# One transformer layer with hybrid attention, gated MLP and per-layer embedding gate

A Trainium2 kernel in Tile, and a series of changes to it. Each change is traced through the code, then its result is given.

The kernel runs one layer on a 1024-token, 1024-wide activation, splitting many of its fp32 operands into a high and a low part so that `mm3` can form a product from three matmuls. After the attention heads come the output projection, 22 gate/up `Unit` blocks and a down projection of 77 `steps`; the last two use seven block products with operands built from sums and differences. Hidden blocks are spilled to DRAM by DMAs from the GpSimd queue and reloaded by `parts`, whose raw tiles are split on the Scalar and Vector engines. SBUF and PSUM tiles share a few tags with fixed slot counts, and generated semaphores order each write against its readers. Within a tag, tiles get slots in code order, so a slot must be freed by work that does not wait on the tile that wants it.

## The inputs

The reference program's inputs, by name, type and shape:

~~~text
x: float32 [1, 1024, 1024]
p: float32 [1, 1, 1024, 256]
positions: int32 [1, 1024]
attn_norm: float32 [1, 1024]
w_in: float32 [1, 1024, 2816]
hgrn_lb: float32 [1, 256]
hgrn_gnorm: float32 [1, 256]
attn_sinks: float32 [1, 8]
w_out: float32 [1, 1024, 1024]
ffn_norm: float32 [1, 1024]
w_gate: float32 [1, 1024, 2816]
w_up: float32 [1, 1024, 2816]
conv_w: float32 [1, 3, 2816]
conv_b: float32 [1, 2816]
w_down: float32 [1, 2816, 1024]
ple_norm: float32 [1, 1024]
w_ple_gate: float32 [1, 1024, 1024]
w_ple_proj: float32 [1, 256, 1024]
final_norm: float32 [1024]
~~~

## The kernel

This version passes the check below. Parts that the changes do not touch are left out, as marked.

~~~python
import functools
from contextlib import ExitStack
import numpy as np
import concourse.bass as bass
import concourse.tile as tile
from concourse import mybir
from concourse._compat import with_exitstack
F32 = mybir.dt.float32
F32R = mybir.dt.float32r
I32 = mybir.dt.int32
U8 = mybir.dt.uint8
AF = mybir.ActivationFunctionType
ALU = mybir.AluOpType
AX = mybir.AxisListType
PSUM = bass.MemoryType.PSUM
P = 128
T = 1024
D = 1024
KD = D // P
NC = T // P
NF = 22
EPS = 1e-6
H2 = 512
LEVELS = (1, 2, 4, 8, 16, 32, 64)
PIECES = ((0, 512), (512, 768), (768, 1024))
NJ = NF // 2
DOWN = (1, 2, 6, 5, 7, 3, 4)
FT = ["af0", "aq0", "ai0", "af1", "aq1", "ai1", "ag0", "ck0", "cq0", "cv0", "ag1", "ck1", "cq1", "cv1",
      "bk", "bv", "bq0", "bq1", "bq2", "bq3", "cg0", "cg1"]
NS = 3
LATE = ("bq1", "bq2", "bq3", "cg0", "cg1")
C_G1, C_G2, C_G3, C_G4 = 0, 8, 16, 24
C_CW, C_CB, C_GN, C_LB = 32, 32 + 66, 32 + 88, 32 + 90
N_SM = 32 + 92
TWO_PI = 2.0 * np.pi
def _parts():
    parts, rest = [], TWO_PI
    for _ in range(3):
        m, e = np.frexp(rest)
        p = np.ldexp(np.round(m * 256.0), int(e) - 8)
        parts.append(float(p))
        rest -= p
    parts.append(float(np.float32(rest)))
    return parts
PI_PARTS = _parts()
MAGIC = float(1.5 * 2**23)
PI_IN = float(np.nextafter(np.float32(np.pi), np.float32(0)))
DBG = []
@with_exitstack
def trunk(ctx: ExitStack, tc: tile.TileContext, a, out, dbg):
    nc = tc.nc
    V, S, G, TE = nc.vector, nc.scalar, nc.gpsimd, nc.tensor
    cp = ctx.enter_context(tc.tile_pool(name="const", bufs=1))
    big = ctx.enter_context(tc.tile_pool(name="big", bufs=16))
    wp = ctx.enter_context(tc.tile_pool(name="wp", bufs=2))
    ps = ctx.enter_context(tc.tile_pool(name="ps", bufs=1, space=PSUM))
    def dump(name, t):
        if name in dbg:
            nc.sync.dma_start(dbg[name], t.bitcast(F32) if t.dtype == F32R else t)
    def pg(name):
        return ps.tile([P, H2], F32, tag="g", bufs=3, name=name)
    def b1(name):
        return ps.tile([P, H2], F32, tag="b1", bufs=5, name=name)
    def half(h):
        return slice(h * H2, (h + 1) * H2)
    def chunk(c):
        return slice(c * P, (c + 1) * P)
    def split_w(raw, shape, name, e=V):
        hi = wp.tile(shape, F32R, tag="whi", bufs=2, name=f"wh_{name}")
        S.copy(hi, raw)
        lo = wp.tile(shape, F32R, tag="wlo", bufs=2, name=f"wl_{name}")
        e.tensor_tensor(out=lo, in0=raw, in1=hi.bitcast(F32), op=ALU.subtract)
        return hi, lo
    def load_w(src, nk, name, n=P, e=V):
        with tc.high_priority(offset=3000):
            raw = wp.tile([P, nk, n], F32, tag="wraw", bufs=1, name=f"wr_{name}")
            nc.sync.dma_start(raw, src)
            return split_w(raw, [P, nk, n], name, e)
    def mm3(o, wh, wl, xh, xl, first, last, on=False):
        TE.matmul(o, wh, xh, start=first, stop=False, skip_group_check=on)
        TE.matmul(o, wh, xl, start=False, stop=False, skip_group_check=on)
        TE.matmul(o, wl, xh, start=False, stop=last, skip_group_check=on)
    ident = cp.tile([P, P], F32, name="ident")
    small = cp.tile([P, N_SM], F32, name="small")
    ones = cp.tile([P, 2], F32, name="ones")
    rs1 = cp.tile([P, T], F32, tag="rs", bufs=1, name="rs1")
    G.memset(ones, 1.0)
    def col(i):
        return small[:, i:i + 1]
    def rsqrt(y, v, n, pool):
        h = pool.tile([P, n], F32, tag="rq_h", bufs=2, name="rq_h")
        t = pool.tile([P, n], F32, tag="rq_t", bufs=2, name="rq_t")
# ... lines 93 to 101 left out
    def rms_sum(acc, cols, name, rest=None):
# ... lines 103 to 109 left out
        v = cp.tile([P, 8], F32, tag="rb_v", bufs=2, name=f"rb_v{name}")
        y = cp.tile([P, 8], F32, tag="rb_y", bufs=2, name=f"rb_y{name}")
# ... lines 112 to 114 left out
    def rms_spread(y, name):
        pb = b1(f"rb_{name}")
        n = y.shape[-1]
        for c in range(n):
            TE.matmul(pb[:, chunk(c)], y[:, c:c + 1].to_broadcast([P, P]), ident, start=True, stop=True)
        return pb[:, :n * P]
    def rms_bc(acc, rs, cols, name, rest=None):
        y = rms_sum(acc, cols, name, rest)
        n = y.shape[-1]
        for c0 in range(0, n, 4):
            m = min(4, n - c0)
            pb = rms_spread(y[:, c0:c0 + m], name)
            if rs is None:
                return pb
            S.copy(rs[:, cols.start + c0 * P:cols.start + (c0 + m) * P], pb)
    att = tc.tile_pool(name="att", bufs=1)
    ap = att.__enter__()
    lmask = ap.tile([P, 8, P], U8, name="lmask")
    rmask = ap.tile([P, 4, P], F32, name="rmask")
    qdec = ap.tile([P, 2, P], F32, name="qdec")
    kdec = ap.tile([P, 4], F32, name="kdec")
    wmask = ap.tile([P, P], F32, name="wmask")
    tmask = ap.tile([P, P], F32, name="tmask")
    rope = ap.tile([P, 2], F32, name="rope")
    sink = ap.tile([P, 8], F32, name="sink")
    nsink = ap.tile([P, 8], F32, name="nsink")
    xh, xl = [], []
    acc = ap.tile([P, T], F32, tag="zq", bufs=2, name="acc1")
    first = [[(pg if n * 2 + h < 3 else b1)(f"z_{FT[n]}{h}") for h in range(2)] for n in range(NS)]
    S.copy(ones[:, 1:2], ones[:, 0:1])
    idle = ap.tile([P, H2], F32, tag="st", bufs=2, name="idle")
# ... lines 146 to 150 left out
    with tc.high_priority(offset=100000):
        xs = [ap.tile([P, T], F32, tag="zg", bufs=4, name=f"x{k}") for k in range(4)]
        xs += [ap.tile([P, T], F32, tag=t, bufs=1, name=f"x{4 + k}") for k, t in enumerate(("ob", "zo"))]
        both = ap.tile([P, 2, T], F32, tag="ob2", bufs=1, name="x67")
        xs += [both[:, k, :] for k in range(2)]
        for k in range(KD):
            x = xs[k]
            hi = big.tile([P, T], F32R, tag="big", name=f"xh{k}")
            lo = big.tile([P, T], F32R, tag="big", name=f"xl{k}")
            if k % 2 == 0:
                raw = ap.tile([P, 2, NS * P], F32, tag=("s0", "s1", "kt", "zt")[k // 2], bufs=1, name=f"wr_s{k}")
# ... lines 162 to 172 left out
            else:
                sq = ap.tile([P, T], F32, tag="zv", bufs=2, name=f"sq{k}")
# ... lines 175 to 186 left out
    lm32 = ap.tile([P, 8, P], I32, tag="zF", bufs=1, name="lm32")
# ... lines 188 to 206 left out
        def some():
            nonlocal owed
            while owed > 0:
                g = next(fill, None)
                if g is None:
                    break
                owed -= g
# ... lines 214 to 219 left out
    def scaled(dst, o):
        for h in range(2):
            V.tensor_tensor(out=dst[:, half(h)], in0=o[h], in1=rs1[:, half(h)], op=ALU.mult)
    def zt(name, tag, bufs):
        return ap.tile([P, T], F32, tag=tag, bufs=bufs, name=name)
    def plain(o, name, tag, bufs):
        t = zt(name, tag, bufs)
        scaled(t, o)
        return t
    def transposed(src, name, evac):
        for h in range(2):
            pt = b1(f"{name}{h}")
            for c in range(4):
                TE.transpose(pt[:, chunk(c)], src[:, chunk(h * 4 + c)], ident)
            evac(h, pt.rearrange("p (c d) -> p c d", c=4))
    def token_major(src, name, tag, bufs):
        t = ap.tile([P, NC, P], F32, tag=tag, bufs=bufs, name=name)
        transposed(src, "t" + name, lambda h, pt: S.copy(t[:, h * 4:h * 4 + 4, :], pt))
        return t
    def gate(o, name):
        g = plain(o, name, "zg", 4)
        for h in range(2):
            S.activation(o[h], g[:, half(h)], AF.Sigmoid)
            V.tensor_tensor(out=g[:, half(h)], in0=o[h], in1=g[:, half(h)], op=ALU.mult)
        return g
    def head_out(po, dst):
        pv = po.rearrange("p (c d) -> p c d", c=NC)
        sq = ap.tile([P, NC, 64], F32, tag="kt", bufs=1, name="hsq")
        S.square(sq, pv)
        v = ap.tile([P, NC], F32, tag="hv", bufs=2, name="hv")
        y = ap.tile([P, NC], F32, tag="hy", bufs=2, name="hy")
        V.tensor_reduce(out=v, in_=sq, axis=AX.X, op=ALU.add)
        V.tensor_scalar(out=v, in0=v, scalar1=1.0 / 64, scalar2=EPS, op0=ALU.mult, op1=ALU.add)
        rsqrt(y, v, NC, ap)
        V.tensor_tensor(out=dst.rearrange("p c (e d) -> p (c e) d", e=2), in0=pv,
                        in1=y[:, :, None].to_broadcast([P, NC, 64]), op=ALU.mult)
    def states(kt, vt, decay, name):
        st = ap.tile([P, NC, 2, 64], F32, tag="st", bufs=2, name=f"st{name}")
# ... lines 258 to 290 left out
    def split(src, gain, name, e=V, parts=1):
        hi, lo = [big.tile([P, T], F32R, tag="big", name=x + name) for x in "hl"]
# ... lines 293 to 302 left out
    def gated(zo, g, gain, name):
        def evac(h, pt):
            gv = g[:, half(h)].rearrange("p (c d) -> p c d", c=4)
            if gain is None:
                V.tensor_tensor(out=gv, in0=pt, in1=gv, op=ALU.mult)
            else:
                V.scalar_tensor_tensor(out=gv, in0=pt, scalar=gain, in1=gv, op0=ALU.mult, op1=ALU.mult)
        transposed(zo.rearrange("p c d -> p (c d)"), "g" + name, evac)
        dump("mix" + name, g)
        return g
    lbt = ap.tile([P, 2], F32, name="lbt")
    oml = ap.tile([P, 2], F32, name="oml")
# ... lines 315 to 320 left out
    def hgrn_f(j, of):
        f = zt(f"f{j}", "zf", 1)
        k = zt(f"k{j}", "zk", 2)
        scaled(f, of)
        S.activation(k, f, AF.Sigmoid, scale=-1.0)
        S.activation(f, f, AF.Sigmoid)
        V.tensor_scalar(out=k, in0=k, scalar1=oml[:, j:j + 1], scalar2=None, op0=ALU.mult)
        V.tensor_scalar(out=f, in0=f, scalar1=oml[:, j:j + 1], scalar2=lbt[:, j:j + 1], op0=ALU.mult, op1=ALU.add)
        return f, k
    def hgrn_q(j, o):
        q = ap.tile([P, 2, 2, H2], F32, tag=("qs", "ob2")[j], bufs=1, name=f"q{j}")
        for hd in range(2):
            r = slice(hd * 64, hd * 64 + 64)
            G.memset(q[r, :, 1 - hd, :], 0.0)
        for h in range(2):
            for hd in range(2):
                r = slice(hd * 64, hd * 64 + 64)
                V.tensor_tensor(out=q[r, h, hd, :], in0=o[h][r], in1=rs1[r, half(h)], op=ALU.mult)
        return q
# ... lines 340 to 342 left out
        def odd(n, x):
            return x.rearrange("p e (b two m) -> p e b two m", two=2, m=LEVELS[n])[:, :, :, 1, :]
        def diagonal(h):
            for hd in range(2):
                r = slice(hd * 64, hd * 64 + 64)
                pt = b1(f"l{j}d{h}{hd}")
                for c in range(4):
                    tk = chunk(h * 4 + c)
                    TE.matmul(pt[:, chunk(c)], k[r, tk], q[r, h, hd, chunk(c)], start=True, stop=True)
                V.tensor_tensor(out=sT[hd][:, half(h)].rearrange("p (c t) -> p c t", c=4),
                                in0=pt.rearrange("p (c t) -> p c t", c=4),
                                in1=ident[:, None, :].to_broadcast([P, 4, P]), op=ALU.mult)
# ... lines 355 to 399 left out
    cosT = ap.tile([P, T], F32, name="cosT")
    sinT = ap.tile([P, T], F32, name="sinT")
# ... lines 402 to 424 left out
    def beside(work, side):
        side = iter(side)
        for t in work:
            yield t
            next(side, None)
        for _ in side:
            pass
    def roped(o, name, tag, bufs):
        z = zt(name, tag, bufs)
        t = zt("t" + name, "ob" if name in ("ck0", "cq0") else "zf", 1)
        for h in range(2):
            for i in range(4):
                j = i ^ 1
                S.copy(t[32 * j:32 * j + 32, half(h)], o[h][32 * i:32 * i + 32])
            V.tensor_tensor(out=z[:, half(h)], in0=o[h], in1=cosT[:, half(h)], op=ALU.mult)
        (G if name in LATE else V).tensor_tensor(out=t, in0=t, in1=sinT, op=ALU.mult)
        V.tensor_tensor(out=z, in0=z, in1=t, op=ALU.add)
        return z
    def retention(j, zo, k, q, v):
        sT = [zt(f"sc{j}{hd}", f"s{hd}", 1) for hd in range(2)]
        kt = ap.tile([P, NC, P], F32, tag="kt", bufs=1, name=f"kc{j}")
        def evac(h, pt):
            V.tensor_tensor(out=kt[:, h * 4:h * 4 + 4, :].rearrange("p c (e d) -> p c e d", e=2),
                            in0=pt.rearrange("p c (e d) -> p c e d", e=2),
                            in1=kdec[:, None, 2 * j:2 * j + 2, None].to_broadcast([P, 4, 2, 64]), op=ALU.mult)
# ... lines 450 to 467 left out
    def window(k, vt, heads):
        ks2, kl2 = k
        vd = ap.tile([P, NC, P], F32, tag="kt", bufs=1, name="vd")
# ... lines 471 to 473 left out
        def first(i, hd, n0):
            if hd == 0 and n0 == 0:
                live[i] = heads(i)
            if n0 == 0:
                live[i, hd] = [ap.tile([P, NC], F32, tag=t, bufs=2, name=f"{t}{i}{hd}") for t in ("bmx", "bden")]
# ... lines 479 to 484 left out
            pr = ap.tile([P, 2, P], F32, tag="pr", bufs=2, name=f"pr{i}{hd}{n0}")
# ... lines 486 to 503 left out
        def second(i, hd, n0, pr):
            tp = b1(f"tb{i}{hd}{n0}")
            pT = ap.tile([P, 2, 2, P], F32, tag="pT", bufs=3, name=f"pT{i}{hd}{n0}")
            for u in range(2):
                TE.transpose(tp[:, chunk(u)], pr[:, u, :], ident)
            tv = tp[:, :2 * P].rearrange("p (u t) -> p u t", u=2)
            S.copy(pT[:, 1, :, :], tv)
            V.tensor_tensor(out=pT[:, 0, :, :], in0=tv, in1=tmask[:, None, :].to_broadcast([P, 2, P]), op=ALU.mult)
            return pT
        def third(i, hd, n0, pT):
# ... lines 514 to 523 left out
            if n0 == NC - 2:
                mx, den = live[i, hd]
                hh = i + 4 * hd
                es = ap.tile([P, NC], F32, tag="bes", bufs=2, name=f"es{i}{hd}")
# ... lines 528 to 542 left out
    def window_out(i, zo):
        hi = big.tile([P, T], F32R, tag="big", name=f"hmb{i}")
        lo = big.tile([P, T], F32R, tag="big", name=f"lmb{i}")
        def evac(h, pt):
            pt = pt.rearrange("p c d -> p (c d)")
            S.copy(hi[:, half(h)], pt)
            V.tensor_tensor(out=lo[:, half(h)], in0=pt, in1=hi[:, half(h)].bitcast(F32), op=ALU.subtract)
        transposed(zo.rearrange("p c d -> p (c d)"), f"mb{i}", evac)
        dump(f"mixb{i}", hi)
        return hi, lo
# ... lines 553 to 555 left out
    def keep(name, fn):
        def post(o):
            got[name] = fn(o)
        return project(name, post)
    def tiles_of(*gens):
        for g in gens:
            yield from g
    def value(n, tag="zt", bufs=1):
        return keep(n, lambda o: plain(o, n, tag, bufs))
    def rot(n, tag):
        return keep(n, lambda o: roped(o, n, tag, 2))
    def gates(n):
        return keep(n, lambda o: gate(o, n))
    def out_tile(n, tag="zo"):
        return ap.tile([P, NC, P], F32, tag=tag, bufs=1, name=n)
    def gain(j):
        return small[:, C_GN + j:C_GN + j + 1]
    mix = {}
    def mix_tile(name, z, gate, gain):
        mix[name] = gated(z, got[gate], gain, name)
        yield 0.9
# ... lines 577 to 589 left out
    zc = [out_tile(f"oc{j}", ("zo", "zF")[j]) for j in range(2)]
    mixed_in(retention(0, zc[0], got["ck0"], got["cq0"], got["cv0"]),
             tiles_of(rot("ck1", "zk"), mix_tile("a1", z, "ag1", gain(1)), rot("cq1", "zq"), value("cv1")), 1, 5.0)
    mixed_in(retention(1, zc[1], got["ck1"], got["cq1"], got["cv1"]),
             tiles_of(rot("bk", "zk"), value("bv"), rot("bq0", "zq")), 1)
    vb = token_major(got["bv"], "vb", "zv", 2)
    kl2 = [ap.tile([P, T], F32R, tag="st", bufs=2, name=f"kl{hd}") for hd in range(2)]
    ks2 = [ap.tile([P, T], F32R, tag=f"s{hd}", bufs=1, name=f"kh{hd}") for hd in range(2)]
    for hd in range(2):
        r = slice(hd * 64, hd * 64 + 64)
        for x in (0, 64):
            S.copy(ks2[hd][x:x + 64], got["bk"][r])
        for x in (0, 64):
            V.tensor_tensor(out=kl2[hd][x:x + 64], in0=got["bk"][r], in1=ks2[hd][r].bitcast(F32), op=ALU.subtract)
    zb = [None] * 4
    def heads(i):
        q = []
        qs = ap.tile([P, 2, T], F32R, tag="qs", bufs=1, name=f"qs{i}")
        for hd in range(2):
            r = slice(hd * 64, hd * 64 + 64)
            o = slice(64 - hd * 64, P - hd * 64)
            t = qs[:, hd, :]
            S.copy(t[r], got[f"bq{i}"][r])
            V.tensor_tensor(out=t[o], in0=got[f"bq{i}"][r], in1=t[r].bitcast(F32), op=ALU.subtract)
            q.append(t)
        if i == 1:
            both = ap.tile([P, 2, NC, P], F32, tag="ob2", bufs=1, name="ob12")
            zb[1:3] = [both[:, x, :, :] for x in range(2)]
        elif i != 2:
            zb[i] = ap.tile([P, NC, P], F32, tag="zt" if i else "ob", bufs=1, name=f"ob{i}")
# ... lines 620 to 622 left out
    mh = [split(mix[n], None, n, G) for n in ("a0", "a1")]
    mh += [window_out(i, zb[i]) for i in range(4)]
    mh += [split(gated(zc[j], got[f"cg{j}"], None, f"c{j}"), None, f"c{j}") for j in range(2)]
    att.__exit__(None, None, None)
    fp = ctx.enter_context(tc.tile_pool(name="ffn", bufs=1))
    dp = ctx.enter_context(tc.tile_pool(name="spill", bufs=1, space=bass.MemoryType.DRAM))
    BUFS = {"hx": 6, "r": 8, "gs": 1, "cv": 1, "us": 2, "w4": 1, "w5": 1, "ws": 3}
    def f4(tag, name, shape=(P, T), dt=F32):
        if tag == "big":
            return big.tile(list(shape), dt, tag="big", name=name)
        if tag in ("wraw", "whi", "wlo"):
            return wp.tile(list(shape), dt, tag=tag, bufs=1 if tag == "wraw" else 2, name=name)
        return fp.tile(list(shape), dt, tag=tag, bufs=BUFS[tag], name=name)
    def two(tile_):
        return tile_.rearrange("p (a t) -> p a t", a=2)
    def hl(hi, lo, src, e=V):
        S.copy(hi, src)
        e.tensor_tensor(out=lo, in0=src, in1=hi.bitcast(F32), op=ALU.subtract)
    def sum_squares(acc, src, first, cols=slice(0, T), tag="us", e=G):
        if first:
            S.square(acc[:, cols], src[:, cols])
        else:
            sq = f4(tag, "sq2")
            S.square(sq[:, cols], src[:, cols])
            e.tensor_tensor(out=acc[:, cols], in0=acc[:, cols], in1=sq[:, cols], op=ALU.add)
    r_dram = [dp.tile([P, T], F32, name=f"rd{d}") for d in range(KD)]
    pp_dram = [dp.tile([KD, P, H2], F32, name=f"ppd{h}") for h in range(2)]
    he_dram = dp.tile([NJ, P, H2], F32, name="hed")
    ho_dram, ta_dram, tb_dram = [dp.tile([NJ, P, T], F32, name=n) for n in ("hod", "tad", "tbd")]
    s_dram = dp.tile([4, NJ, P, H2], F32, name="sd")
    B = {n: [None] * 4 for n in range(1, 8)}
    acc2 = f4("ws", "acc2")
    r = [f4("r", f"r{d}") for d in range(KD)]
    pT = []
    wpp = []
    def load_raw(src, name, n):
        with tc.high_priority(offset=3000):
            raw = f4("wraw" if n < 3 else ("w4", "w5", "wraw")[n % 3], f"wr_{name}", (P, KD, P))
            nc.sync.dma_start(raw, src)
            return split_w(raw, [P, KD, P], name)
    def out_tile_half(d, h):
        wh, wl = load_raw(a["w_out"][d], f"wo{d}{h}", 8 * h + d)
        c = half(h)
        nc.sync.dma_start(r[d][:, c], a["xT"][d][:, c])
        o = pg(f"o{d}{h}")
        for k in range(KD):
            mm3(o, wh[:, k, :], wl[:, k, :], mh[k][0][:, c], mh[k][1][:, c], k == 0, k == KD - 1)
        V.tensor_tensor(out=r[d][:, c], in0=o, in1=r[d][:, c], op=ALU.add)
        G.dma_start(r_dram[d][:, c], r[d][:, c])
        sum_squares(acc2, r[d], d == 0, c, tag="ws", e=G if d < KD - 2 else V)
    def norm(d, h, rs):
        c = half(h)
        V.scalar_tensor_tensor(out=r[d][:, c], in0=r[d][:, c], scalar=col(C_G2 + d), in1=rs, op0=ALU.mult, op1=ALU.mult)
    def first_halves(rs):
        for j in range(4):
            t = f4("hx", f"b1{j}", (P, 2, 2, H2), F32R)
            for i in range(2):
                norm(j + 4 * i, 0, rs)
                hl(t[:, 0, i, :], t[:, 1, i, :], r[j + 4 * i][:, half(0)])
                B[1 + i][j] = (t[:, 0, i, :], t[:, 1, i, :])
    def load_p():
        for h in range(2):
            raw = f4(("gs", "cv")[h], f"p{h}", (P, 2, H2))
            nc.sync.dma_start(raw, a["pT"][:, :, half(h)])
            t = f4("hx", f"pT{h}", (P, 2, 2, H2), F32R)
            hl(t[:, 0], t[:, 1], raw)
            pT.append(t)
    for d in range(KD):
# ... lines 691 to 701 left out
    for n, (h, i, d) in enumerate((h, i, d) for h in range(2) for i in range(2) for d in range(4)):
# ... lines 703 to 706 left out
        if d % 2 == 0:
            st = f4(("gs", "cv", "us")[n // 2 % 3], f"pst{n}", (P, 2, H2))
        S.copy(st[:, d % 2, :], o)
        if d % 2:
            G.dma_start(pp_dram[h][i * 4 + d - 1:i * 4 + d + 1].rearrange("d p t -> p d t"), st)
        if n == 1:
            with tc.high_priority(offset=100):
                y = rms_sum(acc2, half(1), "r1")
        if n == 3:
            with tc.high_priority(offset=5):
                rs2 = rms_spread(y, "r1")
    def form(n, j, src, tag):
        t = f4(tag, f"b{n}{j}", (P, 2, H2), F32R)
        hl(t[:, 0], t[:, 1], src)
        B[n][j] = (t[:, 0], t[:, 1])
    def minus(out, x, y):
        V.tensor_tensor(out=out, in0=x, in1=y, op=ALU.subtract)
    def weights_up_1(f):
        g = f4("ws" if f == 2 else "w5" if f > 2 and f % 2 else "wraw", f"wg{f}")
        nc.sync.dma_start(g.rearrange("p (k c) -> p k c", k=KD), a["w_gu"][f, 0])
        hi, lo = [f4(t, f"{t}g{f}", dt=F32R) for t in ("whi", "wlo")]
        hl(hi, lo, g)
        return g, {n + 1: (hi[:, half(n)], lo[:, half(n)]) for n in range(2)}
    def weights_up_2(f, g, A):
        u = f4("ws", f"wu{f}")
        nc.sync.dma_start(u.rearrange("p (k c) -> p k c", k=KD), a["w_gu"][f, 1])
        def put(src, ns, hi, lo):
            hl(hi, lo, src)
            for i, n in enumerate(ns):
                A[n] = (hi[:, half(i)], lo[:, half(i)])
        s = f4("ws", f"s12{f}")
        V.tensor_tensor(out=s[:, half(0)], in0=u[:, half(0)], in1=u[:, half(1)], op=ALU.add)
        minus(u[:, half(0)], g[:, half(0)], u[:, half(0)])
        minus(s[:, half(1)], s[:, half(0)], g[:, half(0)])
        t = f4("hx", f"f12{f}", (P, 2, T), F32R)
        put(s, (5, 6), t[:, 0], t[:, 1])
        minus(g[:, half(1)], g[:, half(1)], s[:, half(1)])
        put(u, (7, 4), *[f4(t, f"{c}f34{f}", dt=F32R) for c, t in zip("hl", ("r", "r") if f else ("us", "w5"))])
        t = f4("w4", f"f4{f}", dt=F32R)
        put(g[:, half(1)], (3,), t[:, half(0)], t[:, half(1)])
    class Unit:
        def __init__(self, f, A):
            self.f, self.A = f, A
            self.bank = {}
        def prod(self, n):
            to = {2: "a", 5: "d", 3: "d"}.get(n, "b")
            first = to not in self.bank
            if first:
                self.bank[to] = (pg if to == "a" else b1)(f"g{to}{self.f}")
            wh, wl = [x.rearrange("p (k c) -> p k c", k=4) for x in self.A[n]]
            for k in range(4):
                xh, xl = B[n][k]
                mm3(self.bank[to], wh[:, k, :], wl[:, k, :], xh, xl, first and k == 0, k == 3, not first)
        def early(self):
            self.prod(1)
            self.prod(2)
        def rest(self):
            f, bank = self.f, self.bank
            gs, cv, us = [f4(t, f"{t}{f}") for t in ("gs", "cv", "us")]
            g0, g1 = [gs[:, half(i)] for i in range(2)]
            u0, u1 = [us[:, half(i)] for i in range(2)]
            def w(j):
                return col(C_CW + 3 * f + j)
            def copy(out, to):
                S.copy(out, bank[to])
            def plus(out, to):
                V.tensor_tensor(out=out, in0=bank[to], in1=out, op=ALU.add)
            def conv():
                S.activation(cv, gs, AF.Identity, bias=col(C_CB + f), scale=w(2))
                V.scalar_tensor_tensor(out=cv[:, 1:], in0=gs[:, :T - 1], scalar=w(1), in1=cv[:, 1:],
                                       op0=ALU.mult, op1=ALU.add)
                V.scalar_tensor_tensor(out=cv[:, 2:], in0=gs[:, :T - 2], scalar=w(0), in1=cv[:, 2:],
                                       op0=ALU.mult, op1=ALU.add)
                S.activation(cv, cv, AF.Gelu_apprx_tanh)
            if f < 3:
                copy(g0, "b")
                plus(g0, "a")
            if f == 0:
                self.prod(5)
                copy(u1, "d")
                self.prod(3)
                copy(g1, "d")
# ... lines 789 to 791 left out
                self.prod(7)
                plus(u1, "b")
            else:
                if f > 2:
                    s1 = fp.tile([P, H2], F32, tag="s1", bufs=1, name=f"s1{f}")
                    self.prod(1)
                    copy(s1, "b")
                    self.prod(5)
                    copy(u1, "d")
                self.prod(6)
                copy(g1, "b")
                if f > 2:
                    self.prod(2)
                    V.tensor_tensor(out=g0, in0=bank["a"], in1=s1, op=ALU.add)
                else:
                    self.prod(5)
                    copy(u1, "d")
                self.prod(7)
                plus(u1, "b")
                self.prod(3)
                plus(g1, "d")
                conv()
            self.prod(4)
            V.tensor_tensor(out=u0, in0=bank["b"], in1=cv[:, half(0)], op=ALU.mult)
            V.tensor_tensor(out=u1, in0=u1, in1=cv[:, half(1)], op=ALU.mult)
            j = f // 2
            if f % 2 == 0:
                sent[f] = G.dma_start(he_dram[j], u1)
                even.append(us)
                return
            e0, e1 = [even[j][:, half(i)] for i in range(2)]
            t1, t2 = [cv[:, half(i)] for i in range(2)]
            minus(t1, e0, e1)
            minus(t2, u0, t1)
            G.dma_start(ta_dram[j], cv)
            minus(e0, u0, e0)
            minus(e1, u1, t2)
            G.dma_start(ho_dram[j], us)
            sent[f] = G.dma_start(tb_dram[j], even[j])
    def sums_down(n):
        j, c = n // 2, slice(n % 2 * 256, n % 2 * 256 + 256)
        t = cp.tile([P, 4, 256], F32, tag="rs", bufs=1, name=f"sd{n}")
        with tc.issue_after(sent[min(n + 2, NF - 1)].ins):
            G.dma_start(t, a["w_dn"][:, j, :, c].rearrange("b p c -> p b c"))
        a11, a12, a21, a22 = [t[:, i, :] for i in range(4)]
        V.tensor_tensor(out=a22, in0=a21, in1=a22, op=ALU.add)
        minus(a21, a11, a21)
        minus(a11, a22, a11)
        minus(a12, a12, a11)
        G.dma_start(s_dram[:, j, :, c].rearrange("b p c -> p b c"), t)
    even, sent = [], {}
    lft = [t[:, half(0)] for t in r]
    rgt = [t[:, half(1)] for t in r]
    with tc.high_priority(offset=3000):
        raw, A0 = weights_up_1(0)
        weights_up_2(0, raw, A0)
    for j in range(4):
        norm(j, 1, rs2)
        minus(lft[j], rgt[j], lft[j])
        form(5, j, lft[j], "big")
    with tc.high_priority(offset=3000):
        raw, A1 = weights_up_1(1)
        raw2, A2 = weights_up_1(2)
    for j in range(4):
        norm(j + 4, 1, rs2)
        form(3, j, rgt[j + 4], "big")
    for j in range(4):
        minus(lft[j], rgt[j + 4], lft[j])
        form(6, j, lft[j], "big")
    for j in range(4):
        minus(rgt[j], rgt[j + 4], rgt[j])
        form(7, j, rgt[j], "big")
    for j in range(4):
        minus(lft[j + 4], lft[j + 4], lft[j])
        form(4, j, lft[j + 4], "r")
    units = [Unit(0, A0), Unit(1, A1), Unit(2, A2)]
    for x in units:
        x.early()
    weights_up_2(1, raw, A1)
    units[0].rest()
    units[1].rest()
    with tc.high_priority(offset=150):
        weights_up_2(2, raw2, A2)
    units[2].rest()
    for f in range(3, NF):
        with tc.high_priority(offset=3000):
            raw, A = weights_up_1(f)
            weights_up_2(f, raw, A)
        sums_down(f - 3)
        Unit(f, A).rest()
    for n in range(NF - 3, NF):
        sums_down(n)
    steps = [(i, j) for i in DOWN for j in range(NJ)]
    raws = {}
    wd = a["w_dn"]
    OPERANDS = {1: (wd[0], he_dram), 2: (wd[1], ho_dram[:, :, half(1)]), 4: (wd[3], tb_dram[:, :, half(1)]),
                6: (s_dram[0], ta_dram[:, :, half(1)]), 3: (s_dram[1], ho_dram[:, :, half(0)]),
                7: (s_dram[2], tb_dram[:, :, half(0)]), 5: (s_dram[3], ta_dram[:, :, half(0)])}
    def load_steps(t, x0, n, which):
        x = x0
        while x < x0 + n:
            i, j = steps[x]
            m = min(x0 + n - x, NJ - j)
            nc.sync.dma_start(t[:, x - x0:x - x0 + m, :], OPERANDS[i][which][j:j + m].rearrange("j p t -> p j t"))
            x += m
    LAST = 6 * NJ // 2
    def parts(g):
        with tc.high_priority(offset=300):
            if g % 2 == 0:
                raws[g // 2] = f4("hx", f"hr{g}", (P, 4, H2))
                load_steps(raws[g // 2], 2 * g, min(4, len(steps) - 2 * g), 1)
            n = min(2, len(steps) - 2 * g)
            rw = f4(("wraw", "ws", "ws")[g % 3], f"wdr{g}", (P, 2, H2))
            load_steps(rw, 2 * g, n, 0)
            tags = ("whi", "wlo") if g < 2 or g >= LAST and (g - LAST) % 3 else ("r", "r") if g < LAST else ("big", "big")
            got = []
            for raw, ts in ((rw, tags), (raws[g // 2][:, g % 2 * 2:g % 2 * 2 + 2, :], ("big", "big"))):
                hi, lo = [f4(t, f"{c}{'wh'[len(got)]}d{g}", (P, 2, H2), F32R) for c, t in zip("hl", ts)]
                hl(hi[:, :n], lo[:, :n], raw[:, :n])
                got.append((hi, lo))
        return got
    r = [None] * KD
    r2 = []
    gs3 = {}
    acc3 = []
    TAGS3 = [("r", "r")] * 4 + [("gs", "cv"), ("us", "us"), ("w4", "w5"), ("big", "big")]
    def residual(i):
        t = f4("hx", f"rr{i}", (P, 2, T))
        for d in (2 * i, 2 * i + 1):
            r[d] = t[:, d % 2, :]
            nc.sync.dma_start(r[d], r_dram[d])
        r2.append(t)
    def done(d, h):
        c = half(h)
        if not acc3:
            acc3.append(f4("ws", "acc3"))
        if d == (0 if h else 4):
            S.square(acc3[0][:, c], r[d][:, c])
        else:
            sq = fp.tile([P, H2], F32, tag="s1", bufs=1, name=f"sq{d}{h}")
            S.square(sq, r[d][:, c])
            V.tensor_tensor(out=acc3[0][:, c], in0=acc3[0][:, c], in1=sq, op=ALU.add)
        if d < 4:
            if h:
                return
            c = slice(0, T)
        if d not in gs3:
            gs3[d] = [f4(t, f"{c}p{d}", dt=F32R) for t, c in zip(TAGS3[d], "hl")]
        hi, lo = gs3[d]
        S.mul(hi[:, c], r[d][:, c], col(C_G3 + d))
        V.scalar_tensor_tensor(out=lo[:, c], in0=r[d][:, c], scalar=col(C_G3 + d), in1=hi[:, c].bitcast(F32),
                               op0=ALU.mult, op1=ALU.subtract)
    wpg = {}
    def gate_weights(d):
        with tc.high_priority(offset=300 if d > 2 else 0):
            raw = f4("us" if d < 3 else "ws" if d % 2 else "wraw", f"wpg{d}")
            nc.sync.dma_start(raw.rearrange("p (k c) -> p k c", k=KD), a["w_pg"][d])
            tags = ("whi", "wlo") if d in (3, 4) else ("big", "big")
            hi, lo = [f4(t, f"{c}pg{d}", dt=F32R) for t, c in zip(tags, "hl")]
            hl(hi, lo, raw)
            wpg[d] = [x.rearrange("p (k c) -> p k c", k=KD) for x in (hi, lo)]
    TO = {1: (0, 1), 6: (0, 0), 7: (4, 0), 4: (4, 1), 2: (0, 1), 5: (4, 0), 3: (0, 0)}
    DONE = {2: (0, 1), 7: (4, 0), 3: (0, 0), 4: (4, 1)}
    got = {}
    bank = {}
    todo = []
    for n, (i, j) in enumerate(steps):
        if n % 2 == 0:
            got[n // 2] = parts(n // 2)
        if n in (4, 6, 12, 15):
            residual((4, 6, 12, 15).index(n))
        if n > 5 * NJ and todo or todo and j % 2:
            done(*todo.pop(0))
        (wh, wl), (xh, xl) = got[n // 2]
        to = "y" if i in (2, 5, 3) else "x"
        new = i in (1, 2, 5)
        if new and j == 0:
            bank[to] = [(pg if (d < 2 if to == "y" else d == 0) else b1)(f"d{i}{d}") for d in range(4)]
        for d in range(4):
            mm3(bank[to][d], wh[:, n % 2, d * P:d * P + P], wl[:, n % 2, d * P:d * P + P], xh[:, n % 2, :],
                xl[:, n % 2, :], new and j == 0, j == NJ - 1, not new)
        if j == NJ - 1:
            d0, h = TO[i]
            for d in range(4):
                V.tensor_tensor(out=r[d0 + d][:, half(h)], in0=bank[to][d], in1=r[d0 + d][:, half(h)], op=ALU.add)
            if i in DONE:
                todo += [(DONE[i][0] + d, DONE[i][1]) for d in range(4)]
            if i in (2, 6, 5):
                gate_weights((2, 6, 5).index(i))
    for x in todo:
        done(*x)
    for d in range(3, KD):
        gate_weights(d)
    rs3 = cp.tile([P, T], F32, tag="rs", bufs=1, name="rs3")
    acc4 = []
    def embed(n, t0, t1, before):
        c = slice(t0, t1)
        w = t1 - t0
        ogs, pts = [], []
        def gate_in(d):
            t = f4("big", f"pt{d}{n}")[:, :w]
            V.tensor_tensor(out=t, in0=ogs[d], in1=rs3[:, c], op=ALU.mult)
            S.activation(t, t, AF.Sigmoid)
            V.tensor_tensor(out=t, in0=pts[d // 2][:, d % 2, :], in1=t, op=ALU.mult)
            V.tensor_tensor(out=r[d][:, c], in0=r[d][:, c], in1=t, op=ALU.add)
            if d < KD - 1:
                sum_squares(acc4[0], r[d], d == 0, c, "ws", V)
            else:
                V.tensor_tensor(out=t, in0=r[d][:, c], in1=r[d][:, c], op=ALU.mult)
                last_sq.append(t)
            S.mul(r[d][:, c], r[d][:, c], col(C_G4 + d))
        for d in range(KD):
            if d % 2 == 0:
                with tc.high_priority(offset=200):
                    t = f4("hx", f"ppt{d}{n}", (P, 2, w))
                    h = t0 // H2
                    G.dma_start(t, pp_dram[h][d:d + 2, :, t0 - h * H2:t1 - h * H2].rearrange("d p t -> p d t"))
                    pts.append(t)
            g0, g1 = wpg[d]
# ... lines 1011 to 1013 left out
            ogs.append(og)
            if n == 0 and d == 0:
                rms_bc(acc3[0], rs3, half(0), "p0")
                acc4.append(f4("ws", "acc4"))
            if n == 0 and d == 4:
                rms_bc(acc3[0], rs3, half(1), "p1")
            if n and d == 1:
                before()
            if d:
                gate_in(d - 1)
        gate_in(KD - 1)
    def finish(n, t0, t1):
        c = slice(t0, t1)
        w = t1 - t0
        pb = rms_bc(acc4[0][:, c], None, slice(0, w), f"f{n}", last_sq[n])
        for d in range(0, KD, 2):
            V.tensor_tensor(out=r2[d // 2][:, :, c], in0=r2[d // 2][:, :, c],
                            in1=pb[:, None, :].to_broadcast([P, 2, w]), op=ALU.mult)
            nc.sync.dma_start(out[d:d + 2, :, c].rearrange("d p t -> p d t"), r2[d // 2][:, :, c])
# ... lines 1033 to 1038 left out
INV_FREQ = [float.fromhex(s) for s in (
# ... lines 1040 to 1044 left out
def constants():
    t = np.arange(P)
    s = t[:, None]
    lm = np.zeros((P, 8, P), np.int32)
    for n, m in enumerate(LEVELS):
        lm[:, n + 1, :] = (s // (2 * m) == t // (2 * m)) & (s // m % 2 == 0) & (t // m % 2 == 1)
    gam = 1.0 - 2.0 ** (-5.0 - np.arange(4))
    rel = np.maximum(t - s, 0)
    rm = np.stack([np.where(t >= s, 0.125 * g ** rel, 0.0) for g in gam], 1)
    qd = np.zeros((P, 2, P))
    for j in range(2):
        for hd in range(2):
            qd[hd * 64:hd * 64 + 64, j, :] = gam[2 * j + hd] ** (t + 1.0)
    kd = 0.125 * gam[None, :] ** (127.0 - s)
    own = np.where(t <= s, 0.0, -1.0e30)
    lm[:, 0, :] = t > s
    tm = s > t
    ro = np.zeros((P, 2))
    ro[:, 0] = np.tile(INV_FREQ, 4)
    ro[:, 1] = np.where(t % 64 < 32, -1.0, 1.0)
    f = np.float32
    return {"ident": np.eye(P, dtype=f), "lmask": lm, "rmask": rm.astype(f),
            "qdec": qd.astype(f), "kdec": kd.astype(f), "wmask": own.astype(f), "tmask": tm.astype(f),
            "rope": ro.astype(f)}
def columns():
    base = dict(aq=0, af=256, ai=512, ag=768, bq=1024, bk=1536, bv=1664, cq=1792, ck=2048, cv=2304, cg=2560)
    cols = []
    for n in FT:
# ... lines 1073 to 1076 left out
        else:
            o = 128 * int(n[2]) if len(n) > 2 else 0
            cols += list(range(b + o, b + o + 128))
    return np.array(cols)
def mix_rows():
    def b(i):
        return [*range(256 + 64 * i, 320 + 64 * i), *range(512 + 64 * i, 576 + 64 * i)]
    return np.array([*range(0, 256), *b(0), *b(1), *b(2), *b(3), *range(768, 1024)])
def tiles(w):
    k, n = w.shape
    return w.reshape(k // P, P, n // P, P).transpose(2, 1, 0, 3)
def pairs(w):
    k, n = w.shape
    return w.reshape(k // (2 * P), 2, P, n).transpose(0, 2, 1, 3)
def cols(v):
    return v.reshape(-1, P).T
def layout(x, p, positions, attn_norm, w_in, hgrn_lb, hgrn_gnorm, attn_sinks, w_out, ffn_norm, w_gate, w_up, conv_w,
           conv_b, w_down, ple_norm, w_ple_gate, w_ple_proj, final_norm):
    cw = conv_w[0].reshape(3, NF, P).transpose(2, 1, 0).reshape(P, 3 * NF)
    a = {
        "xT": x[0].T.reshape(KD, P, T),
        "pT": p[0, 0].T.reshape(2, P, T).transpose(1, 0, 2),
        "pos": positions.reshape(1, T),
        "w_in": tiles(w_in[0][:, columns()])[NS:],
        "w_first": pairs(w_in[0][:, columns()[:NS * P]]),
        "w_out": tiles(w_out[0][mix_rows()]),
        "w_gu": np.stack([tiles(w_gate[0]), tiles(w_up[0])], 1),
        "w_pg": tiles(w_ple_gate[0]),
        "w_pp": tiles(w_ple_proj[0]).reshape(2, 4, P, 2, P).transpose(0, 2, 1, 3, 4).reshape(2, P, 8, P),
        "sinks": attn_sinks.reshape(1, 8),
        "small": np.concatenate([cols(attn_norm[0]), cols(ffn_norm[0]), cols(ple_norm[0]), cols(final_norm), cw,
                                 cols(conv_b[0]), cols(hgrn_gnorm[0]), cols(hgrn_lb[0])], 1),
    }
    a["w_dn"] = w_down[0].reshape(NJ, 2, P, 2, H2).transpose(3, 1, 0, 2, 4).reshape(4, NJ, P, H2)
    a.update(constants())
    return {n: np.ascontiguousarray(v) for n, v in a.items()}
def kernel(**inputs):
    import concourse.bacc as _bacc
    from concourse.bass_utils import run_bass_kernel_spmd as _run
    nc = _bacc.Bacc("TRN2", target_bir_lowering=False, num_devices=1)
    arrays = layout(**{n: np.asarray(v) for n, v in inputs.items()})
    aps = {n: nc.dram_tensor(n, v.shape, mybir.dt.from_np(v.dtype), kind="ExternalInput").ap()
           for n, v in arrays.items()}
    out = nc.dram_tensor("out", (KD, P, T), F32, kind="ExternalOutput").ap()
    dbg = {n: nc.dram_tensor("dbg_" + n, s, F32, kind="ExternalOutput").ap() for n, s in DBG}
    with tile.TileContext(nc) as tc:
        trunk(tc, aps, out, dbg)
    r = _run(nc, [arrays], core_ids=[0])
    y = r.results[0]["out"]
    return np.ascontiguousarray(y.reshape(D, T).T).reshape(1, T, D)
~~~

## The check

Each version is built for the chip and then run in the instruction-level simulator with its race detector on. The run must end, and the outputs must be finite and agree with the reference within bounds. A version can fail by a data race (a PSUM bank conflict among them), a semaphore race, a deadlock, NaN or inf, wrong values, a read of memory that it has not written, or a refusal by the build. The simulator fills memory that was never written with NaN and refuses most reads of bytes that still belong to an earlier tile. Tile gives a tile its slot at its first write; tiles of one tag take their slots in the order in which the code first writes them, while other ready work may be reordered; a deadlock over slots is found when the kernel is built.

## Change 1, to the kernel above

~~~diff
--- before.py
+++ after.py
@@ -958,10 +958,9 @@
     for n, (i, j) in enumerate(steps):
         if n % 2 == 0:
             got[n // 2] = parts(n // 2)
-        if n in (4, 6, 12, 15):
-            residual((4, 6, 12, 15).index(n))
-        if n > 5 * NJ and todo or todo and j % 2:
-            done(*todo.pop(0))
+        if n == 4:
+            for x in range(4):
+                residual(x)
         (wh, wl), (xh, xl) = got[n // 2]
         to = "y" if i in (2, 5, 3) else "x"
         new = i in (1, 2, 5)
~~~

All four `residual` loads are issued at `n == 4`, and the in-loop `done` call is removed, so every `todo` entry is processed after the `steps` loop. Two things are to be checked: whether the six `hx` slots serve the later `hr` tiles with all four `rr` tiles live, and whether the deferred `done` calls still fill `acc3` and every `gs3` tile before they are read.

The `hx` tag has six slots, and the `n == 4` test follows `parts(2)`, so the first writes run `hr0`, `hr2`, `rr0` to `rr3`: six tiles. `hr0` is last read in `parts(1)`, printed at `n == 2`, and `hr2` in `parts(3)` at `n == 6`. `hr4` comes at `n == 8` and takes the slot of `hr0`. Each later `hr` tile finds the slot of the one two places before it, already copied into `big` tiles. Two slots beside four residuals are enough, and `r[0]` to `r[3]` exist before their first addition at `n == 10`.

After the loop `todo` holds sixteen pairs: `(0..3, 1)`, `(4..7, 0)`, `(0..3, 0)`, `(4..7, 1)`. The first pair squares straight into half 1 of `acc3` and the fifth into half 0; seven more add to each half. `done(d, 0)` forms both halves of `gs3[d]` for `d < 4`, and for `d >= 4` each call forms its own. The eight `r` slots they take were last needed by `parts(32)`, whose matmuls end at `n == 65`. No printed line reads `acc3` or `gs3` earlier.

Verdict: it passes the check.

Result: the version passed the check.

## Change 2, on top of change 1

~~~diff
--- before.py
+++ after.py
@@ -647,9 +647,11 @@
             e.tensor_tensor(out=acc[:, cols], in0=acc[:, cols], in1=sq[:, cols], op=ALU.add)
     r_dram = [dp.tile([P, T], F32, name=f"rd{d}") for d in range(KD)]
     pp_dram = [dp.tile([KD, P, H2], F32, name=f"ppd{h}") for h in range(2)]
-    he_dram = dp.tile([NJ, P, H2], F32, name="hed")
-    ho_dram, ta_dram, tb_dram = [dp.tile([NJ, P, T], F32, name=n) for n in ("hod", "tad", "tbd")]
-    s_dram = dp.tile([4, NJ, P, H2], F32, name="sd")
+    he_dram = [dp.tile([P, H2], F32, name=f"hed{j}") for j in range(NJ)]
+    ho_dram = [dp.tile([P, T], F32, name=f"hod{j}") for j in range(NJ)]
+    ta_dram = [dp.tile([P, T], F32, name=f"tad{j}") for j in range(NJ)]
+    tb_dram = [dp.tile([P, T], F32, name=f"tbd{j}") for j in range(NJ)]
+    s_dram = [dp.tile([4, P, H2], F32, name=f"sd{j}") for j in range(NJ)]
     B = {n: [None] * 4 for n in range(1, 8)}
     acc2 = f4("ws", "acc2")
     r = [f4("r", f"r{d}") for d in range(KD)]
@@ -816,9 +818,10 @@
             V.tensor_tensor(out=u1, in0=u1, in1=cv[:, half(1)], op=ALU.mult)
             j = f // 2
             if f % 2 == 0:
-                sent[f] = G.dma_start(he_dram[j], u1)
+                G.dma_start(he_dram[j], u1)
                 even.append(us)
                 return
+            G.dma_start(ho_dram[j], us)
             e0, e1 = [even[j][:, half(i)] for i in range(2)]
             t1, t2 = [cv[:, half(i)] for i in range(2)]
             minus(t1, e0, e1)
@@ -826,20 +829,18 @@
             G.dma_start(ta_dram[j], cv)
             minus(e0, u0, e0)
             minus(e1, u1, t2)
-            G.dma_start(ho_dram[j], us)
-            sent[f] = G.dma_start(tb_dram[j], even[j])
+            G.dma_start(tb_dram[j], even[j])
     def sums_down(n):
         j, c = n // 2, slice(n % 2 * 256, n % 2 * 256 + 256)
         t = cp.tile([P, 4, 256], F32, tag="rs", bufs=1, name=f"sd{n}")
-        with tc.issue_after(sent[min(n + 2, NF - 1)].ins):
-            G.dma_start(t, a["w_dn"][:, j, :, c].rearrange("b p c -> p b c"))
+        G.dma_start(t, a["w_dn"][j][:, :, c].rearrange("b p c -> p b c"))
         a11, a12, a21, a22 = [t[:, i, :] for i in range(4)]
         V.tensor_tensor(out=a22, in0=a21, in1=a22, op=ALU.add)
         minus(a21, a11, a21)
         minus(a11, a22, a11)
         minus(a12, a12, a11)
-        G.dma_start(s_dram[:, j, :, c].rearrange("b p c -> p b c"), t)
-    even, sent = [], {}
+        G.dma_start(s_dram[j][:, :, c].rearrange("b p c -> p b c"), t)
+    even = []
     lft = [t[:, half(0)] for t in r]
     rgt = [t[:, half(1)] for t in r]
     with tc.high_priority(offset=3000):
@@ -883,30 +884,25 @@
         sums_down(n)
     steps = [(i, j) for i in DOWN for j in range(NJ)]
     raws = {}
-    wd = a["w_dn"]
-    OPERANDS = {1: (wd[0], he_dram), 2: (wd[1], ho_dram[:, :, half(1)]), 4: (wd[3], tb_dram[:, :, half(1)]),
-                6: (s_dram[0], ta_dram[:, :, half(1)]), 3: (s_dram[1], ho_dram[:, :, half(0)]),
-                7: (s_dram[2], tb_dram[:, :, half(0)]), 5: (s_dram[3], ta_dram[:, :, half(0)])}
-    def load_steps(t, x0, n, which):
-        x = x0
-        while x < x0 + n:
-            i, j = steps[x]
-            m = min(x0 + n - x, NJ - j)
-            nc.sync.dma_start(t[:, x - x0:x - x0 + m, :], OPERANDS[i][which][j:j + m].rearrange("j p t -> p j t"))
-            x += m
-    LAST = 6 * NJ // 2
+    def operands(i, j):
+        w = a["w_dn"][j]
+        x = {1: w[0], 2: w[1], 4: w[3], 6: s_dram[j][0], 3: s_dram[j][1], 7: s_dram[j][2], 5: s_dram[j][3]}[i]
+        y = {1: he_dram[j], 2: ho_dram[j][:, half(1)], 3: ho_dram[j][:, half(0)], 5: ta_dram[j][:, half(0)],
+             6: ta_dram[j][:, half(1)], 7: tb_dram[j][:, half(0)], 4: tb_dram[j][:, half(1)]}[i]
+        return x, y
     def parts(g):
         with tc.high_priority(offset=300):
             if g % 2 == 0:
                 raws[g // 2] = f4("hx", f"hr{g}", (P, 4, H2))
-                load_steps(raws[g // 2], 2 * g, min(4, len(steps) - 2 * g), 1)
+                for x in range(4 * (g // 2), min(len(steps), 4 * (g // 2) + 4)):
+                    nc.sync.dma_start(raws[g // 2][:, x % 4, :], operands(*steps[x])[1])
             n = min(2, len(steps) - 2 * g)
-            rw = f4(("wraw", "ws", "ws")[g % 3], f"wdr{g}", (P, 2, H2))
-            load_steps(rw, 2 * g, n, 0)
-            tags = ("whi", "wlo") if g < 2 or g >= LAST and (g - LAST) % 3 else ("r", "r") if g < LAST else ("big", "big")
+            rw = f4("ws" if g % 2 else "wraw", f"wdr{g}", (P, 2, H2))
+            for x in range(n):
+                nc.sync.dma_start(rw[:, x, :], operands(*steps[2 * g + x])[0])
             got = []
-            for raw, ts in ((rw, tags), (raws[g // 2][:, g % 2 * 2:g % 2 * 2 + 2, :], ("big", "big"))):
-                hi, lo = [f4(t, f"{c}{'wh'[len(got)]}d{g}", (P, 2, H2), F32R) for c, t in zip("hl", ts)]
+            for raw, tags in ((rw, ("whi", "wlo")), (raws[g // 2][:, g % 2 * 2:g % 2 * 2 + 2, :], ("big", "big"))):
+                hi, lo = [f4(t, f"{c}{t}d{g}", (P, 2, H2), F32R) for c, t in zip("hl", tags)]
                 hl(hi[:, :n], lo[:, :n], raw[:, :n])
                 got.append((hi, lo))
         return got
@@ -931,10 +927,6 @@
             sq = fp.tile([P, H2], F32, tag="s1", bufs=1, name=f"sq{d}{h}")
             S.square(sq, r[d][:, c])
             V.tensor_tensor(out=acc3[0][:, c], in0=acc3[0][:, c], in1=sq, op=ALU.add)
-        if d < 4:
-            if h:
-                return
-            c = slice(0, T)
         if d not in gs3:
             gs3[d] = [f4(t, f"{c}p{d}", dt=F32R) for t, c in zip(TAGS3[d], "hl")]
         hi, lo = gs3[d]
@@ -974,11 +966,11 @@
             for d in range(4):
                 V.tensor_tensor(out=r[d0 + d][:, half(h)], in0=bank[to][d], in1=r[d0 + d][:, half(h)], op=ALU.add)
             if i in DONE:
-                todo += [(DONE[i][0] + d, DONE[i][1]) for d in range(4)]
+                d0, h = DONE[i]
+                for d in range(4):
+                    done(d0 + d, h)
             if i in (2, 6, 5):
                 gate_weights((2, 6, 5).index(i))
-    for x in todo:
-        done(*x)
     for d in range(3, KD):
         gate_weights(d)
     rs3 = cp.tile([P, T], F32, tag="rs", bufs=1, name="rs3")
@@ -1106,7 +1098,7 @@
         "small": np.concatenate([cols(attn_norm[0]), cols(ffn_norm[0]), cols(ple_norm[0]), cols(final_norm), cw,
                                  cols(conv_b[0]), cols(hgrn_gnorm[0]), cols(hgrn_lb[0])], 1),
     }
-    a["w_dn"] = w_down[0].reshape(NJ, 2, P, 2, H2).transpose(3, 1, 0, 2, 4).reshape(4, NJ, P, H2)
+    a["w_dn"] = w_down[0].reshape(NJ, 2, P, 2, H2).transpose(0, 3, 1, 2, 4).reshape(NJ, 4, P, H2)
     a.update(constants())
     return {n: np.ascontiguousarray(v) for n, v in a.items()}
 def kernel(**inputs):
~~~

The spilled operands become one DRAM tile per `j`, `w_dn` is laid out by `j`, operand tags and store order change, and `done` runs at once, one half per call. Two things are to be checked: whether `operands` pairs the same weight block and activation half for every step, and whether `gs3` and `acc3` get their slots mid-loop while `parts` keeps enough for its own tiles.

The new transpose gives `w_dn[j][b]` where the version it starts from had `w_dn[b][j]`; `b` is two times the column half plus the parity in both. Products 1, 2 and 4 pair blocks 0, 1 and 3 with `he`, `ho` half 1 and `tb` half 1. Products 6, 3, 7 and 5 pair sums 0 to 3 with `ta` half 1, `ho` half 0, `tb` half 0 and `ta` half 0. These are the seven pairs of `OPERANDS`. The earlier `ho_dram` store reads `us`, which nothing writes in between.

`parts` now takes `whi` and `wlo`, two slots each, so the pair of `parts(g)` waits only for the matmuls of `parts(g - 2)`. All eight `r` slots are therefore free for `gs3[0]` to `gs3[3]` at `n == 21`. `acc3` keeps one `ws` slot and the odd `wdr` tiles use the other two. The `us` raws of `gate_weights` come at `n` 21, 32 and 43 and are split at once, before `gs3[5]` takes both `us` slots at `n == 54`. In `big`, eight long-lived tiles leave eight slots for two tiles per call.

Verdict: it passes the check.

Result: the version passed the check.

## Change 3, to the kernel above

~~~diff
--- before.py
+++ after.py
@@ -931,10 +931,6 @@
             sq = fp.tile([P, H2], F32, tag="s1", bufs=1, name=f"sq{d}{h}")
             S.square(sq, r[d][:, c])
             V.tensor_tensor(out=acc3[0][:, c], in0=acc3[0][:, c], in1=sq, op=ALU.add)
-        if d < 4:
-            if h:
-                return
-            c = slice(0, T)
         if d not in gs3:
             gs3[d] = [f4(t, f"{c}p{d}", dt=F32R) for t, c in zip(TAGS3[d], "hl")]
         hi, lo = gs3[d]
~~~

In `done`, the early return and the full-width column range for `d < 4` are removed, so each call forms only its own half of `gs3[d]`. Two things are to be checked: whether both halves of `gs3[0]` to `gs3[3]` are written from finished `r[d]` values, and whether the eight `r` slots can hold those tiles alongside the `r` tiles `parts` still requests.

`done(d, 1)` for `d < 4` is queued when product 2 ends at `n == 21`, after products 1 and 2 have both been added to half 1 of `r[d]`. `done(d, 0)` is queued after product 3, the second of the two that feed half 0. Each half would be formed from finished values, so the first place holds.

`todo` is popped at odd `j`, so `done(0, 1)` to `done(3, 1)` run at `n` 23, 25, 27 and 29. Each now takes two `r` slots for `gs3[d]`, and after the fourth all eight are taken. `parts(g)` for `g` from 2 to 32 asks for `("r", "r")` too. `parts(14)` at `n == 28` precedes the last pair; `parts(15)` at `n == 30` finds no slot.

The `gs3` tiles cannot leave, because `done(d, 0)` still writes their other half. That call needs product 3, steps 55 to 65, whose weight pairs are `r` tiles of `parts(27)` to `parts(32)`, first written after those of `parts(15)`. So `parts(15)` waits for `gs3`, `gs3` for product 3, and product 3 for `parts(15)`: a deadlock.

Verdict: it deadlocks.

Result: the version deadlocked.

~~~text
DeadlockException: Deadlock detected!
Tile wdr18_8177 (needed by I-8178, InstDMACopy from kernel.py::895) is waiting for a slot of tag 'wraw' of pool 'wp' (bufs=1); all of that tag's slots are held by wdr15_8055.
Tile wdr19_8211 (needed by I-8212, InstDMACopy from kernel.py::895) is waiting for a slot of tag 'ws' of pool 'ffn' (bufs=3); all of that tag's slots are held by acc3_7910, wdr16_8092, wdr17_8141.
Tile hr24_8395 (needed by I-8396, InstDMACopy from kernel.py::895) is waiting for a slot of tag 'hx' of pool 'ffn' (bufs=6); all of that tag's slots are held by hr20_8245, hr22_8325, rr0_7551, rr1_7588, rr2_7707, rr3_7756.
[cut]
~~~

## Change 4, on top of change 2

~~~diff
--- before.py
+++ after.py
@@ -921,12 +921,7 @@
         c = half(h)
         if not acc3:
             acc3.append(f4("ws", "acc3"))
-        if d == (0 if h else 4):
-            S.square(acc3[0][:, c], r[d][:, c])
-        else:
-            sq = fp.tile([P, H2], F32, tag="s1", bufs=1, name=f"sq{d}{h}")
-            S.square(sq, r[d][:, c])
-            V.tensor_tensor(out=acc3[0][:, c], in0=acc3[0][:, c], in1=sq, op=ALU.add)
+        sum_squares(acc3[0], r[d], d == (0 if h else 4), c, tag="ws", e=V)
         if d not in gs3:
             gs3[d] = [f4(t, f"{c}p{d}", dt=F32R) for t, c in zip(TAGS3[d], "hl")]
         hi, lo = gs3[d]
@@ -946,7 +941,6 @@
     DONE = {2: (0, 1), 7: (4, 0), 3: (0, 0), 4: (4, 1)}
     got = {}
     bank = {}
-    todo = []
     for n, (i, j) in enumerate(steps):
         if n % 2 == 0:
             got[n // 2] = parts(n // 2)
~~~

`done` now accumulates squares through `sum_squares`, with scratch `sq2` from `ws` instead of a half-width `s1` tile, and the unused `todo` list is removed. Two things are to be checked: whether the three `ws` slots serve `acc3`, `sq2` and the `wdr` tiles in first-write order without a cycle, and whether each half of `acc3` is initialised by its first call and summed over the intended columns.

`acc3` is first written at `n == 21` and keeps one of the three `ws` slots through the loop. The other two pass between the `wdr` tiles of odd `g` and the `sq2` tiles, fourteen in all. A `wdr` tile is last read by `hl` in the same `parts` call, which needs a `whi` and a `wlo` slot; those come free with the matmuls of `parts(g - 2)`, printed before. An `sq2` tile is written by `S.square(sq[:, cols], src[:, cols])` and last read by the `e.tensor_tensor` on the next line. Every holder is thus released by work that waits on no later `ws` tile, so no circle can form.

The calls follow products 2, 7, 3 and 4. `done(0, 1)` comes first for half 1 and `done(4, 0)` first for half 0, exactly where `d == (0 if h else 4)` is true, so each half of `acc3` starts with a plain square. Seven more calls add to each half. `cols` is `half(h)`; the other half of `sq2` is neither written nor read. No remaining line uses `todo`.

Verdict: it passes the check.

Result: the version passed the check.

## Change 5, on top of change 2

~~~diff
--- before.py
+++ after.py
@@ -626,7 +626,7 @@
     att.__exit__(None, None, None)
     fp = ctx.enter_context(tc.tile_pool(name="ffn", bufs=1))
     dp = ctx.enter_context(tc.tile_pool(name="spill", bufs=1, space=bass.MemoryType.DRAM))
-    BUFS = {"hx": 6, "r": 8, "gs": 1, "cv": 1, "us": 2, "w4": 1, "w5": 1, "ws": 3}
+    BUFS = {"hx": 6, "r": 8, "gs": 1, "cv": 1, "us": 1, "w4": 1, "w5": 1, "ws": 4}
     def f4(tag, name, shape=(P, T), dt=F32):
         if tag == "big":
             return big.tile(list(shape), dt, tag="big", name=name)
@@ -946,7 +946,6 @@
     DONE = {2: (0, 1), 7: (4, 0), 3: (0, 0), 4: (4, 1)}
     got = {}
     bank = {}
-    todo = []
     for n, (i, j) in enumerate(steps):
         if n % 2 == 0:
             got[n // 2] = parts(n // 2)
~~~

`BUFS` gives `us` one slot instead of two and `ws` four instead of three, and the unused `todo` list is removed. Two things are to be checked: whether each odd `Unit` can write its `us` tile while the preceding one is still held in `even`, and whether the two `us` tiles of `gs3[5]` can both be live until their last read.

In Unit 1, `minus(e0, u0, e0)` reads `us0` through `even` and `us1` together, so two `us` tiles overlap there. For `gs3[5]`, both parts are `us` tiles, and `V.scalar_tensor_tensor` writes `lo` while it reads `hi`. One slot satisfies neither place. The build meets an earlier fault first, because tiles of a tag are first written in code order and these are not the first two.

For `f == 0`, `put(u, (7, 4), ...)` places the high part `hf340` in `us`; it serves `A[7]` and `A[4]`. The next `us` tile is `us0`, first written by `copy(u1, "d")` in Unit 0. With one slot, that copy waits until `hf340` has had its last read, `self.prod(4)`.

`prod(4)` adds into `bank["b"]`, which `plus(u1, "b")` must read first. That `plus` also reads `u1`, the half of `us0` that `copy(u1, "d")` fills. So the copy waits for the slot, the slot for `prod(4)`, `prod(4)` for `plus`, and `plus` for the copy. The fourth `ws` slot is of another tag, so the circle is closed.

Verdict: it deadlocks.

Result: the version deadlocked.

~~~text
DeadlockException: Deadlock detected!
Tile wg3_4888 (needed by I-4889, InstDMACopy from kernel.py::728) is waiting for a slot of tag 'w5' of pool 'ffn' (bufs=1); all of that tag's slots are held by lf340_4437.
Tile wg4_5028 (needed by I-5029, InstDMACopy from kernel.py::728) is waiting for a slot of tag 'wraw' of pool 'wp' (bufs=1); all of that tag's slots are held by wg1_4463.
Tile gs1_4711 (needed by I-4714, InstTensorCopy from kernel.py::773) is waiting for a slot of tag 'gs' of pool 'ffn' (bufs=1); all of that tag's slots are held by gs0_4634.
Tile us0_4636 (needed by I-4652, InstTensorCopy from kernel.py::773) is waiting for a slot of tag 'us' of pool 'ffn' (bufs=1); all of that tag's slots are held by hf340_4436.
[cut]
~~~

## Change 6, on top of change 2

~~~diff
--- before.py
+++ after.py
@@ -647,10 +647,8 @@
             e.tensor_tensor(out=acc[:, cols], in0=acc[:, cols], in1=sq[:, cols], op=ALU.add)
     r_dram = [dp.tile([P, T], F32, name=f"rd{d}") for d in range(KD)]
     pp_dram = [dp.tile([KD, P, H2], F32, name=f"ppd{h}") for h in range(2)]
-    he_dram = [dp.tile([P, H2], F32, name=f"hed{j}") for j in range(NJ)]
-    ho_dram = [dp.tile([P, T], F32, name=f"hod{j}") for j in range(NJ)]
-    ta_dram = [dp.tile([P, T], F32, name=f"tad{j}") for j in range(NJ)]
-    tb_dram = [dp.tile([P, T], F32, name=f"tbd{j}") for j in range(NJ)]
+    he_dram = dp.tile([NJ, P, H2], F32, name="hed")
+    ho_dram, ta_dram, tb_dram = [dp.tile([NJ, P, T], F32, name=n) for n in ("hod", "tad", "tbd")]
     s_dram = [dp.tile([4, P, H2], F32, name=f"sd{j}") for j in range(NJ)]
     B = {n: [None] * 4 for n in range(1, 8)}
     acc2 = f4("ws", "acc2")
@@ -724,7 +722,10 @@
     def minus(out, x, y):
         V.tensor_tensor(out=out, in0=x, in1=y, op=ALU.subtract)
     def weights_up_1(f):
-        g = f4("ws" if f == 2 else "w5" if f > 2 and f % 2 else "wraw", f"wg{f}")
+        if f == 1:
+            g = cp.tile([P, T], F32, tag="rs", bufs=1, name="wg1")
+        else:
+            g = f4("ws" if f == 2 else "w5" if f > 2 and f % 2 else "wraw", f"wg{f}")
         nc.sync.dma_start(g.rearrange("p (k c) -> p k c", k=KD), a["w_gu"][f, 0])
         hi, lo = [f4(t, f"{t}g{f}", dt=F32R) for t in ("whi", "wlo")]
         hl(hi, lo, g)
@@ -946,7 +947,6 @@
     DONE = {2: (0, 1), 7: (4, 0), 3: (0, 0), 4: (4, 1)}
     got = {}
     bank = {}
-    todo = []
     for n, (i, j) in enumerate(steps):
         if n % 2 == 0:
             got[n // 2] = parts(n // 2)
~~~

`he_dram`, `ho_dram`, `ta_dram` and `tb_dram` become single DRAM tiles indexed by `j`, `wg1` moves from `wraw` to the one-slot `rs` tag, and the unused `todo` list is removed. Two things are to be checked: whether `rs` passes from `rs1` to `wg1` to `sd0` with no overlapping lifetimes, and whether each load through `operands` follows the store of the same slice.

Printed readers of `rs1` are `scaled` and `hgrn_q`, which write attention-pool tiles and are called before `att.__exit__`, so they wait on nothing that follows it. `wg1` is the next `rs` tile, of the same 4 KiB per partition. It is read by `hl` in `weights_up_1(1)` and last by the `put` into `f41` in `weights_up_2(1)`, which waits for the `w4` slot of `f40` until Unit 0's `prod(3)`. `sd0`, the third tile, is first written in `sums_down(0)`, in the `f == 3` trip. Neither `weights_up_2(1)` nor Unit 0 reads anything that `sums_down` makes, so the one slot passes on without a circle.

The stores into `he_dram[j]`, `ho_dram[j]`, `ta_dram[j]` and `tb_dram[j]` all lie in the 22 `rest` calls, printed before the `steps` loop. Every load in `parts` comes after them and names the same `j`. The Trainium skill's page "DMA: Bandwidth & Descriptors" states that only the completion semaphore orders a dependent DMA; that wait is generated from the tile's access history, whatever the priority. No store follows a load, so tracking one large tile adds no circular wait.

Verdict: it passes the check.

Result: the version passed the check.

## Change 7, on top of change 2

~~~diff
--- before.py
+++ after.py
@@ -921,12 +921,7 @@
         c = half(h)
         if not acc3:
             acc3.append(f4("ws", "acc3"))
-        if d == (0 if h else 4):
-            S.square(acc3[0][:, c], r[d][:, c])
-        else:
-            sq = fp.tile([P, H2], F32, tag="s1", bufs=1, name=f"sq{d}{h}")
-            S.square(sq, r[d][:, c])
-            V.tensor_tensor(out=acc3[0][:, c], in0=acc3[0][:, c], in1=sq, op=ALU.add)
+        sum_squares(acc3[0], r[d], d == (0 if h else 4), c, tag="ws", e=V)
         if d not in gs3:
             gs3[d] = [f4(t, f"{c}p{d}", dt=F32R) for t, c in zip(TAGS3[d], "hl")]
         hi, lo = gs3[d]
@@ -935,7 +930,7 @@
                                op0=ALU.mult, op1=ALU.subtract)
     wpg = {}
     def gate_weights(d):
-        with tc.high_priority(offset=300 if d > 2 else 0):
+        with tc.high_priority(offset=500 if d > 2 else 0):
             raw = f4("us" if d < 3 else "ws" if d % 2 else "wraw", f"wpg{d}")
             nc.sync.dma_start(raw.rearrange("p (k c) -> p k c", k=KD), a["w_pg"][d])
             tags = ("whi", "wlo") if d in (3, 4) else ("big", "big")
@@ -946,7 +941,6 @@
     DONE = {2: (0, 1), 7: (4, 0), 3: (0, 0), 4: (4, 1)}
     got = {}
     bank = {}
-    todo = []
     for n, (i, j) in enumerate(steps):
         if n % 2 == 0:
             got[n // 2] = parts(n // 2)
~~~

`done` uses `sum_squares` with `ws` scratch instead of `s1`, `gate_weights` for `d > 2` gets priority offset 500 instead of 300, and unused `todo` is removed. Two things are to be checked: whether `acc3`, `sq2`, `wdr` and the `wpg` raws can share three `ws` slots in code order, and whether the raised priority leaves every `whi`, `wlo` and `big` slot obtainable.

In `ws` the first writes from `n == 21` are `acc3`, then odd `wdr` and `sq2` tiles, and after the loop `wpg3`, `wpg5` and `wpg7`, then `acc4` and the `sq2` tiles of `embed`. `acc3` stays, which leaves two slots. A `wdr` tile is released by `hl` in its own `parts` call, an `sq2` by the `e.tensor_tensor` on the line after its square, and a `wpg` raw by the `hl` in its own `gate_weights` call. None of these waits on a later `ws` tile. Each half of `acc3` starts with a square, at `d == 0` for half 1 and `d == 4` for half 0.

The offset 500 lets ready work go sooner, but first writes within a tag keep code order. In `whi` and `wlo`, the pairs of `wpg[3]` and `wpg[4]` follow those of `parts(37)` and `parts(38)`, whose matmuls at `n` 74 to 76 need no gate weight from after the loop. In `big`, `wpg[0]` to `wpg[2]` hold six slots, `gs3[7]` two and `wpg[5]` to `wpg[7]` six: fourteen of sixteen once the tiles of `parts` have gone. Every request can therefore be met.

Verdict: it passes the check.

Result: the version passed the check.
